# A change to a kernel

A Trainium2 kernel in Tile for eight cores. Each change is traced through the code before it is run; then its result is given, and at the end why.

## The inputs

From the reference program:

~~~python
D_MODEL = 1024
BATCH = 1
SEQ = 1024
DEPTH = 1
DEC_BATCH = 1
DEC_SEQ = 1024
PAST_LEN = 128
ATT_HEADS = 8
HEAD_DIM = 64
ATT_WIDTH = ATT_HEADS * HEAD_DIM
SSM_WIDTH = D_MODEL - ATT_WIDTH
SSM_GROUP_CH = 16
SSM_GROUPS = SSM_WIDTH // SSM_GROUP_CH
SSM_STATE = 64
MIX_WIDTH = ATT_WIDTH + SSM_WIDTH
IN_COLS = 3 * ATT_WIDTH + SSM_WIDTH
D_FF = 4 * D_MODEL
PLE_DIM = 256
NUM_BUCKETS = 32
REL_MAX_DISTANCE = 1024
DIL_WINDOWS = (128, 512, 2048)
DIL_RATES = (1, 4, 16)
DT_MIN = 0.001
DT_MAX = 0.1
RMS_EPS = 1e-6
NEG_INF = -1e30
kernel_name = 'hybrid_s5_dilated_attention_encoder'
_first_inputs = setup_float32
_narrow_inputs = setup_float32
~~~

The reference program's inputs, by name, type and shape, before any split over the cores:

~~~text
x_prompt: bfloat16 [1, 1024, 1024]
x_sample: bfloat16 [1, 1024, 1024]
p_prompt: bfloat16 [1, 1, 1024, 256]
p_sample: bfloat16 [1, 1, 1024, 256]
rel_bias: bfloat16 [32, 8]
g_mix: bfloat16 [1, 1024]
w_in: bfloat16 [1, 1024, 2048]
ssm_a_re: bfloat16 [1, 2, 32, 64]
ssm_a_im: bfloat16 [1, 2, 32, 64]
ssm_log_dt: bfloat16 [1, 2, 32]
ssm_b_re: bfloat16 [1, 2, 32, 64, 16]
ssm_b_im: bfloat16 [1, 2, 32, 64, 16]
ssm_c_re: bfloat16 [1, 2, 32, 16, 64]
ssm_c_im: bfloat16 [1, 2, 32, 16, 64]
ssm_d: bfloat16 [1, 32, 16]
w_glu: bfloat16 [1, 512, 512]
b_glu: bfloat16 [1, 512]
g_att_out: bfloat16 [1, 512]
g_ssm_out: bfloat16 [1, 512]
w_out: bfloat16 [1, 1024, 1024]
g_mlp: bfloat16 [1, 1024]
w_mlp1: bfloat16 [1, 1024, 4096]
w_mlp2: bfloat16 [1, 4096, 1024]
g_ple: bfloat16 [1, 1024]
w_ple_gate: bfloat16 [1, 1024, 1024]
w_ple_proj: bfloat16 [1, 256, 1024]
g_final: bfloat16 [1024]
~~~

## The kernel

This version passes the check below. Parts that the changes do not touch are left out, as marked.

~~~python
import math
import numpy as np
import ml_dtypes
from concourse import bass, mybir
BF = mybir.dt.bfloat16
F32 = mybir.dt.float32
ACTF = mybir.ActivationFunctionType
ALU = mybir.AluOpType
AX = mybir.AxisListType
NEG = -30000.0
EPS = 1e-6
TWO_PI = 6.283185
J4 = ("core_b", "hbm")
LS = 896
def input_shard_spec():
    return {
        "rel_bias": (None, J4),
        "ssm_a_re": (None, None, J4, None),
        "ssm_a_im": (None, None, J4, None),
        "ssm_log_dt": (None, None, J4),
        "ssm_b_re": (None, None, J4, None, None),
        "ssm_b_im": (None, None, J4, None, None),
        "ssm_c_re": (None, None, J4, None, None),
        "ssm_c_im": (None, None, J4, None, None),
        "ssm_d": (None, J4, None),
    }
def _bucket(delta):
    n = -delta
    ret = np.where(n < 0, 16, 0)
    n = np.abs(n)
    nf = np.maximum(n, 1).astype(np.float32)
    large = 8 + (np.log(nf / np.float32(8)) / np.float32(math.log(128.0)) * np.float32(8)).astype(np.int32)
    large = np.minimum(large, 15)
    return ret + np.where(n < 8, n, large)
def _bias_tables():
    dls, stats = [], []
    for sgn in (1, -1):
        dl = sgn * (np.arange(384) - 191)
        dls.append(dl)
        stats.append(np.where(np.abs(dl) <= 64, 0.0, NEG))
        dl = sgn * 4 * (np.arange(512) - 255)
        mult = (np.abs(dl) <= 256).astype(np.float64) + (dl % 16 == 0)
        dls.append(dl)
        stats.append(np.where(mult > 0, np.log(np.maximum(mult, 1.0)), NEG))
    dl = np.concatenate(dls)
    st = np.concatenate(stats).astype(np.float32)
    oh = (np.arange(32)[:, None] == _bucket(dl)[None, :]).astype(np.float32)
    return oh, np.stack([st, st])
def kernel(tc, ins, outs):
    nc = tc.nc
    bf16 = ml_dtypes.bfloat16
    groups = [list(range(8))]
    pid = nc.partition_id()
    jj = pid % 4
    cb = np.zeros((128, 128 * 3 + 32 + 1), np.float32)
    cb[:, 0:128] = np.eye(128)
# ... lines 57 to 68 left out
    LT = oh.shape[1]
# ... lines 70 to 73 left out
    d_vec = nc.dram_tensor("bias_vec", [2, LT], BF)
    from contextlib import ExitStack
    es = ExitStack()
    pool = es.enter_context(tc.sbuf_pool(name="main", bufs=1))
    psum = es.enter_context(tc.psum_pool(name="ps", bufs=5))
    def sb(name, shape, dt, off):
        return pool.tile(shape, dt, name=name, offset=off)
    def ps(name, shape=(128, 512), dt=F32):
        return psum.tile(list(shape), dt, name=name, tag="ps")
    def ps2(name):
        return psum.tile([128, 512], F32, name=name, tag="ps2", bufs=3)
    K = 1024
    w1 = [None] * 8
    wo = sb("wo", [128, 8, 1024], BF, 64 * K)
    wp = sb("wp", [128, 2, 1024], BF, 96 * K)
    wgl = sb("wgl", [128, 4, 512], BF, 100 * K)
# ... lines 90 to 92 left out
    small = 105 * K + 512
    xown = sb("xown", [128, 2, 1024], BF, 107 * K)
    rec_g = sb("rec_g", [128, 8, 128], BF, 111 * K)
    rec_a = sb("rec_a", [128, 8, 128], BF, 113 * K)
    AB = 115 * K
# ... lines 98 to 130 left out
    SC = 48 * K
# ... lines 132 to 137 left out
    SP = mybir.EngineType.SP
    spo = tc.manual_schedule(engines={SP})
    spo.__enter__()
    xin2 = [sb(f"xin{q}", [128, 2, 1024], BF, 24 * K + q * 4 * K) for q in range(4)]
    nc.sync.dma_start(out=c_b[:], in_=d_cb[:, :])
    for q in range(4):
        nc.sync.dma_start(out=xin2[q][:], in_=xpc[:, 2 * q:2 * q + 2, :], cond=(pid < 4))
    for q in (0, 1, -1, 3, 2):
        if q < 0:
            for u in range(4):
                nc.sync.dma_start(out=xin2[u][:], in_=xqc[:, 2 * u:2 * u + 2, :], cond=(pid >= 4))
            continue
        nc.sync.dma_start(out=wi[:, :, q * 128:(q + 1) * 128], in_=wiv[:, :, bass.ds(jj * 128 + q * 512, 128)])
    so = [small]
    def sm(name, shape, dt):
        n = 1
        for s in shape[1:]:
            n *= s
        b = n * (2 if dt == BF else 4)
        b = (b + 31) // 32 * 32
        t = sb(name, shape, dt, so[0])
        so[0] += b
        assert so[0] <= 107 * K
        return t
    po = [80 * K]
    def pr(name, shape, dt):
        n = 1
        for s in shape[1:]:
            n *= s
        b = n * (2 if dt == BF else 4)
        b = (b + 31) // 32 * 32
        t = sb(name, shape, dt, po[0])
        po[0] += b
        assert po[0] <= 94 * K, po[0]
        return t
    c_f = pr("c_f", [128, 328], F32)
    kvt = c_f[:, 0:72]
# ... lines 175 to 205 left out
    nc.gpsimd.memset(ceps[:], EPS)
    def rstd(dst, ss, scale, eps):
        nc.gpsimd.tensor_scalar(out=dst, in0=ss, scalar1=scale, scalar2=eps, op0=ALU.mult, op1=ALU.add)
        nc.gpsimd.tensor_tensor(out=dst, in0=dst, in1=cneg[:], op=ALU.pow)
    def load_w1(ks, eng=None):
        w1v = ins["w_mlp1"][0].rearrange("(k p) n -> p k n", p=128)
        for k in ks:
            w1[k] = sb(f"w1_{k}", [128, 4096], BF, 8 * K * k)
            (eng or nc.sync).dma_start(out=w1[k][:], in_=w1v[:, k, :])
    EN = mybir.EngineType
    mix = tc.manual_schedule(engines={EN.PE, EN.DVE, EN.Activation, EN.Pool})
    mix.__enter__()
    MAGIC = 12582912.0
    sl = [slice(0, 512), slice(512, 1024)]
    def tt(o_, a, b, op):
        nc.vector.tensor_tensor(out=o_, in0=a, in1=b, op=op)
    def frac(x, tmp, wr):
        nc.vector.tensor_scalar(out=tmp, in0=x, scalar1=MAGIC, scalar2=MAGIC, op0=ALU.add, op1=ALU.subtract)
        nc.vector.tensor_tensor(out=wr, in0=x, in1=tmp, op=ALU.subtract)
    halfpi = pr("halfpi", [128, 1], F32)
# ... lines 226 to 235 left out
    def xt(t):
        return xin2[t // 2][:, t % 2, :]
    def sq(t):
        jk = pool.tile([128, 1024], BF, name="jk", offset=junk_off)
        if t in (3, 5):
            nc.vector.tensor_tensor_reduce(out=jk[:], in0=xt(t), in1=xt(t), scale=1.0, scalar=0.0, op0=ALU.mult,
                                           op1=ALU.add, accum_out=ssx[:, t:t + 1])
        else:
            nc.scalar.activation(out=jk[:], in_=xt(t), func=ACTF.Square, accum_out=ssx[:, t:t + 1])
        rstd(rsx[:, t:t + 1], ssx[:, t:t + 1], 1.0 / 1024, EPS)
    def xs(t):
        xsl[t] = pool.tile([128, 1024], BF, name="xs", offset=xsc_off, bufs=2)
        nc.vector.tensor_scalar(out=xsl[t][:], in0=xt(t), scalar1=rsx[:, t:t + 1], scalar2=None, op0=ALU.mult)
        pxl[t] = ps("px", (128, 8, 128), BF)
        for k in range(8):
            nc.tensor.transpose(pxl[t][:, k, :], xsl[t][:, k * 128:(k + 1) * 128], ident)
    def ev(t, act):
        (nc.scalar.copy if act else nc.vector.tensor_copy)(xT[:, :, t * 128:(t + 1) * 128], pxl[t][:])
    dtc = pr("dtc", [8, 2], F32)
    pa = pr("pa", [8, 4, 128], F32)
# ... lines 256 to 304 left out
        for i, P in enumerate((Pre, Pim)):
# ... lines 306 to 326 left out
    def biasvec():
        for c0 in range(0, LT, 512):
            n = min(512, LT - c0)
            pb = ps("pb")
            nc.tensor.matmul(pb[0:2, 0:n], lhsT=rb[:], rhs=oht[:, c0:c0 + n], start=True, stop=True)
            nc.vector.tensor_tensor(out=bvec[:, c0:c0 + n], in0=pb[0:2, 0:n], in1=stt[:, c0:c0 + n], op=ALU.add)
    gmx = sm("gmx", [128, 8], F32)
    def gains():
        pg = ps("pg", (128, 1024), BF)
        nc.tensor.transpose(pg[:, 0:8], growm[:], ident[0:8, 0:8])
        nc.vector.tensor_copy(gmx[:], pg[:, 0:8])
    def wfold(ks):
        for k in ks:
            nc.vector.tensor_scalar(out=wi[:, k, :], in0=wi[:, k, :], scalar1=gmx[:, k:k + 1], scalar2=None, op0=ALU.mult)
# ... lines 341 to 378 left out
    def hankel(h, off, dims):
        base = d_vec[h, off:off + 1]
        return bass.AP(base.tensor, base.offset, dims)
    for h in range(2):
        for s, dst in ((0, brev), (1, biasT)):
# ... lines 384 to 400 left out
    load_w1((0, 1, 2))
    def zmm(q, hf, nat=False):
        pz = ps("pz")
        for k in range(8):
# ... lines 405 to 421 left out
    def drain(*gs):
        for g in gs:
            for _ in g:
                pass
# ... lines 426 to 434 left out
        def Pb(P):
            return P[:, d * 4:(d + 1) * 4, sx].rearrange("p q s -> p s q").unsqueeze(3).to_broadcast([128, 8, 4, 16])
        def Bb(i):
            return bb[:, i, d * 4:(d + 1) * 4, :].unsqueeze(1).to_broadcast([128, 8, 4, 16])
# ... lines 439 to 469 left out
        def Pc(P):
            return P[:, d * 4:(d + 1) * 4, :].unsqueeze(3).to_broadcast([128, 4, 9, 16])
        def Cc(ri):
            return Csb[:, d * 2 + ri].unsqueeze(2).to_broadcast([128, 4, 9, 16])
        tv = [ca_t[d][:, i, :].rearrange("p (q s h) -> p q s h", q=4, s=9) for i in range(4)]
        for i, (P, ri) in enumerate(((Pre, 0), (Pim, 1), (Pim, 0), (Pre, 1))):
            nc.gpsimd.tensor_tensor(out=tv[i], in0=Pc(P), in1=Cc(ri), op=ALU.mult)
    def CA(d):
        tv = [ca_t[d][:, i, :].rearrange("p (q s h) -> p q s h", q=4, s=9) for i in range(4)]
        for g in range(2):
            r = slice(64 * g, 64 * g + 64)
            tt(CAbd[r, d, 0, :, :, g, :], tv[0][r], tv[1][r], ALU.subtract)
            nc.vector.scalar_tensor_tensor(
                out=CAbd[r, d, 1, :, :, g, :].rearrange("p q s h -> p (q s) h"),
                in0=tv[2][r].rearrange("p q s h -> p (q s) h"), scalar=-1.0,
                in1=tv[3][r].rearrange("p q s h -> p (q s) h"), op0=ALU.mult, op1=ALU.subtract)
    BAT = sb("BAT", [128, 2, 2, 8, 128], BF, SC)
    Bp0 = pr("Bp0", [128, 2, 2, 128], BF)
    def bat(d):
        nc.gpsimd.tensor_copy(Bp0[:, d], BAbd[:, d, :, 0 if d == 0 else 7].rearrange("p r a b c -> p r (a b c)"))
        for ri in range(2):
            pt = ps("pt", (128, 8, 128), BF)
            for s in range(8):
                nc.tensor.transpose(pt[:, s, :], BAbd[:, d, ri, s].rearrange("p a b c -> p (a b c)"), ident)
                if s % 2:
                    yield
            nc.scalar.copy(BAT[:, d, ri], pt[:])
    sinT = sb("sinT", [128, 8, 128], BF, sin_off)
    cosT = sb("cosT", [128, 8, 128], BF, 94 * K)
    nc.scalar.activation(out=sinT[:], in_=e_f[:], func=ACTF.Sin, scale=TWO_PI)
    nc.scalar.activation(out=e_f[:], in_=e_f[:], func=ACTF.Abs)
    nc.scalar.activation(out=cosT[:], in_=e_f[:], func=ACTF.Sin, scale=-TWO_PI, bias=halfpi[:])
    Xsb = sb("Xsb", [128, 2, 8, 128], BF, xsb_off)
    def chunk():
        psx = [ps(f"psx{p}") for p in range(4)]
        for d in range(2):
            for ri in range(2):
                c0 = (d * 2 + ri) * 128
                for t in range(8):
                    for p in range(4):
                        rr = slice(32 * p, 32 * p + 32)
                        nc.tensor.matmul(psx[p][:, c0:c0 + 128], lhsT=BAT[rr, d, ri, 7 - t, :],
                                         rhs=uT[rr, t * 128:(t + 1) * 128], start=(t == 0), stop=(t == 7),
                                         tile_position=(32 * p, 0))
        CA(0)
        for p in range(4):
            v = psx[p][:].rearrange("p (a b) -> p a b", a=4)
            cp = nc.scalar.copy if p < 2 else nc.vector.tensor_copy
            cp(Xsb[:, :, p, :], v[:, 0:2, :])
            cp(Xsb[:, :, 4 + p, :], v[:, 2:4, 127::-1])
        CA(1)
    def cls(t, r, a=None):
        v = t.rearrange("p (m r) -> p r m", r=4)[:, r, :]
        return v if a is None else v[:, a * 128:(a + 1) * 128]
    def win(i):
        return max(0, 128 * i - 64), min(1024, 128 * i + 192)
    UN = [(0, 0), (0, 7)] + [(0, i) for i in range(1, 7)] + [(1, i) for i in range(8)]
    R1 = sb("R1", [65, 1024], BF, xin_off + 5 * K)
    def wid(u):
        return 192 if u in ((0, 0), (0, 7)) else 256
    def spair(h, n):
        Q, Kt = (qA, kA) if h == 0 else (qB, kB)
        mc = 64 if h == 0 else 0
        pS = ps2("pS")
        for e in range(2):
            kd, i = UN[2 * n + e]
            w = wid((kd, i))
            if kd == 0:
                w0, w1_ = win(i)
                nc.tensor.matmul(pS[:, 256 * e:256 * e + w], lhsT=Q[:, 128 * i:128 * i + 128], rhs=Kt[:, w0:w1_],
                                 start=True, stop=True)
            else:
                nc.tensor.matmul(pS[:, 256 * e:256 * e + w], lhsT=cls(Q[:], i // 2, i % 2), rhs=cls(Kt[:], i // 2),
                                 start=True, stop=True)
        for e in range(2):
            kd, i = UN[2 * n + e]
            w = wid((kd, i))
            a0 = (win(i)[0] - (128 * i - 64)) if kd == 0 else 384 - 128 * (i % 2)
            js = pool.tile([128, 256], BF, name="js", offset=junk_off, bufs=2)
            nc.vector.tensor_tensor_reduce(out=js[:, 0:w], in0=pS[:, 256 * e:256 * e + w], in1=biasS[:, h, a0:a0 + w],
                                           scale=1.0, scalar=-1e30, op0=ALU.add, op1=ALU.max,
                                           accum_out=mst[:, 8 * kd + i, mc:mc + 1])
    def rows(h):
        Q = qA if h == 0 else qB
        ms, pr_ = (slice(0, 65), slice(64, 65)) if h == 0 else (slice(0, 1), slice(0, 1))
        pr4s = []
        for b in range(2):
            pr1 = ps("pr1")
            for i in range(4):
                nc.tensor.matmul(pr1[ms, i * 128:i * 128 + 128], lhsT=mst[:, 4 * b + i, ms], rhs=nident, start=True, stop=True)
            nc.scalar.copy(R1[pr_, sl[b]], pr1[pr_, :])
        for b in range(2):
            pr4 = ps("pr4")
            pr4s.append(pr4)
            for i in range(4):
                nc.tensor.matmul(pr4[ms, i * 128:i * 128 + 128], lhsT=mst[:, 8 + 4 * b + i, ms], rhs=nident, start=True, stop=True)
        for b in range(2):
            tt(Q[pr_, :].rearrange("p (m r) -> p r m", r=4)[:, 2 * b:2 * b + 2],
# ... lines 568 to 574 left out
    def vlay():
        for V in (V1, V2):
            pv = ps("pv", (128, 8, 128), BF)
            for i in range(8):
                src = vT[:, i * 128:(i + 1) * 128] if V is V1 else cls(vT[:], i // 2, i % 2)
                nc.tensor.transpose(pv[:, i, :], src, ident)
                if i % 4 == 3:
                    yield
            nc.vector.tensor_copy(V[:, :, 0, 0:64], pv[:, :, 0:64])
            nc.scalar.copy(V[:, :, 1, 64:128], pv[:, :, 64:128])
    dumm = sm("dumm", [128, 1], F32)
    def preload(f):
        nc.scalar.activation(out=dumm[:], in_=ceps[:], func=f)
    def take(g, n):
        for _ in range(n):
            if next(g, None) is None and False:
                break
    def chain(*gs):
        for g in gs:
            yield from g
    fill = chain(bat(0), bat(1), zmm(3, 0), zmm(3, 1), zmm(2, 0, True), zmm(2, 1, True), vlay())
    for n in range(8):
        spair(0, n)
# ... lines 598 to 603 left out
    drain(fill)
    preload(ACTF.Exp)
    chunk()
    PT_off = AB + 10 * K
    pocp = sb("pocp", [128, 2, 512], F32, AB)
    rD = sb("rD", [128, 1024], F32, AB + 14 * K)
    pO = {}
    def tpair(h, n):
        Q, Kt = (qA, kA) if h == 0 else (qB, kB)
        pT = ps2("pT")
        for e in range(2):
            kd, i = UN[2 * n + e]
            w = wid((kd, i))
            o_ = pT[:, 256 * e:256 * e + w]
            if kd == 0:
                w0, w1_ = win(i)
                a0 = w0 - (128 * i - 64)
                nc.tensor.matmul(o_, lhsT=Kt[:, 128 * i:128 * i + 128], rhs=Q[:, w0:w1_], start=True, stop=False)
            else:
                a0 = 384 - 128 * (i % 2)
                nc.tensor.matmul(o_, lhsT=cls(Kt[:], i // 2, i % 2), rhs=cls(Q[:], i // 2), start=True, stop=False)
            nc.tensor.matmul(o_, lhsT=jrev, rhs=biasT[:, h, a0:a0 + w], start=False, stop=True)
        w = wid(UN[2 * n])
        PT = pool.tile([128, 2, 256], BF, name="PT", offset=PT_off, bufs=4)
        nc.scalar.activation(out=PT[:, :, 0:w], in_=pT[:].rearrange("p (e c) -> p e c", e=2)[:, :, 0:w], func=ACTF.Exp)
        return PT
    def opair(h, n, PT):
        po_ = pO[h]
        for e in range(2):
            kd, i = UN[2 * n + e]
            w = wid((kd, i))
            if kd == 1:
                r = i // 2
                oc = (r % 2) * 256
                nc.tensor.matmul(po_[r // 2][:, oc:oc + 256], lhsT=V2[:, i, h, :], rhs=PT[:, e, :],
                                 start=(i % 4 == 0), stop=False, skip_group_check=True)
            else:
                w0, w1_ = win(i)
                pv_ = PT[:, e, 0:w].rearrange("p (m r) -> p r m", r=4)
                for b in range(2):
                    nc.tensor.matmul(po_[b][:].rearrange("p (r m) -> p r m", r=2)[:, :, w0 // 4:w1_ // 4],
                                     lhsT=V1[:, i, h, :], rhs=pv_[:, 2 * b:2 * b + 2], start=False, stop=(i == 7 and n == 0),
                                     skip_group_check=True)
    ORD = [4, 5, 6, 7, 1, 2, 3, 0]
    def att(h, at=-1, hook=None):
        pO[h] = [ps(f"po{h}{b}") for b in range(2)]
        prev = []
        for q_, n in enumerate(ORD):
            if q_ == at:
                hook()
            prev.append((n, tpair(h, n)))
            if len(prev) > 2:
                opair(h, *prev.pop(0))
        for x_ in prev:
            opair(h, *x_)
    pkt = {}
    def mk_pk():
        pk = pkt[0] = ps("pk")
        for p in range(4):
            for d in range(2):
                i0 = 0 if d == 0 else 1
                for ri in range(2):
                    nc.tensor.matmul(pk[32 * p:32 * p + 32, d * 256:(d + 1) * 256],
                                     lhsT=Bp0[:, d, ri, 32 * p:32 * p + 32],
                                     rhs=CAbd[:, d, ri, p, i0:i0 + 8].rearrange("p s a b -> p (s a b)"),
                                     start=(ri == 0), stop=(ri == 1), tile_position=(0, 32 * p))
    att(0, 5, mk_pk)
    for b in range(2):
        nc.scalar.copy(pocp[:, b, :], pO[0][b][:])
    lam = sb("lam", [128, 8, 128], F32, lam_off)
    nc.gpsimd.tensor_copy(lam[:], lam8[:].unsqueeze(2).to_broadcast([128, 8, 128]))
# ... lines 675 to 688 left out
    def lamscan(ri):
        nc.vector.tensor_tensor_scan(out=Gt[:, ri, :], data0=lamf, data1=Zt[:, ri, :], initial=0.0,
                                     op0=ALU.mult, op1=ALU.add)
    tt(r1[:], X0, cf_, ALU.mult)
    tt(r2[:], X1, sf_, ALU.mult)
    tt(Zt[:, 0, :], r1[:], r2[:], ALU.add)
    lamscan(0)
    nc.vector.tensor_copy(dcolf[:], dcol[:])
# ... lines 697 to 699 left out
    pkv = pkt[0][:].rearrange("p (d s q) -> p d s q", d=2, s=8)
    tt(dg[:], dg[:], pkv[:, 0, 0, :], ALU.add)
    tt(KTc[:, 7, :], dg[:], pkv[:, 1, 7, :], ALU.add)
    nc.vector.tensor_copy(KTc[:, 8:15, :], pkv[:, 0, 1:8, :])
    nc.vector.tensor_copy(KTc[:, 0:7, :], pkv[:, 1, 0:7, :])
    for p in range(4):
        r = slice(32 * p, 32 * p + 32)
        nc.gpsimd.tensor_copy(KTbd[r, :, 32 * p:32 * p + 32], KTc[r])
    H = Xsb
    nc.gpsimd.memset(H[:, :, 0:4, 0:1], 0.0)
    nc.gpsimd.memset(H[:, :, 4:8, 127:128], 0.0)
    tt(Zt[:, 1, :], r3[:], r4[:], ALU.subtract)
    lamscan(1)
    def v8(x):
        return x.rearrange("p (a b) -> p a b", a=8)
    for ri in range(2):
        a_, b_ = (r1, r2) if ri == 0 else (r3, r4)
        tt(a_[:], Gt[:, 0, :], cf_ if ri == 0 else sf_, ALU.mult)
        tt(b_[:], Gt[:, 1, :], sf_ if ri == 0 else cf_, ALU.mult)
        op = ALU.subtract if ri == 0 else ALU.add
        tt(H[:, ri, 0:4, 1:128], v8(a_[:])[:, 0:4, 0:127], v8(b_[:])[:, 0:4, 0:127], op)
        tt(H[:, ri, 4:8, 126::-1], v8(a_[:])[:, 4:8, 0:127], v8(b_[:])[:, 4:8, 0:127], op)
    pg2 = ps("pg2", (128, 1024), BF)
    nc.tensor.transpose(pg2[:, 0:28], grow[:], ident[0:28, 0:28])
    nc.vector.tensor_copy(gcol[:, 8:36], pg2[:, 0:28])
    nc.vector.tensor_scalar(out=bgh[:], in0=gcol[:, 32:36], scalar1=0.5, scalar2=None, op0=ALU.mult)
    att(1)
    preload(ACTF.Gelu_apprx_tanh)
    py = [ps(f"py{i}") for i in range(2)]
    for b in range(2):
        for n, dl in enumerate([0] + [x for x in range(-7, 8) if x != 0]):
            lo = max(4 * b, dl, 0)
            hi = min(4 * b + 4, 8 + dl, 8)
            if lo >= hi:
                continue
            nc.tensor.matmul(py[b][:, (lo - 4 * b) * 128:(hi - 4 * b) * 128], lhsT=KTbd[:, 7 + dl, :],
                             rhs=uT[:, (lo - dl) * 128:(hi - dl) * 128], start=(n == 0), stop=False,
                             skip_group_check=True)
    for t in range(8):
        for d in range(2):
            idx = t + 1 if d == 0 else t
            for ri in range(2):
                for p in range(4):
                    nc.tensor.matmul(py[t // 4][32 * p:32 * p + 32, (t % 4) * 128:(t % 4) * 128 + 128],
                                     lhsT=CAbd[:, d, ri, p, idx].rearrange("p a b -> p (a b)"),
                                     rhs=H[:, ri, d * 4 + p, :], start=False, stop=(d == 1 and ri == 1),
                                     tile_position=(0, 32 * p), skip_group_check=True)
    def nat(x, b):
        return x.rearrange("p (th tm c) -> p tm th c", th=2, tm=4)[:, 2 * b:2 * b + 2]
    def rmv(x):
        return x.rearrange("p (tm c th) -> p tm th c", tm=2, th=2)
    hs = [(slice(0, 64), slice(64, 128)), (slice(64, 128), slice(0, 64))]
    src = [[pocp[:, 0, :], pocp[:, 1, :]], [pO[1][0][:], pO[1][1][:]]]
    asend = sb("asend", [128, 8, 128], BF, asend_off)
    av = asend[:].rearrange("p t c -> p (t c)")
    for h in range(2):
        nr, dr = hs[h]
        for b in range(2):
            nc.vector.reciprocal(nat(rD[nr, :], b), rmv(src[h][b][dr, :]))
        for b in range(2):
            tt(nat(av[nr, :], b), rmv(src[h][b][nr, :]), nat(rD[nr, :], b), ALU.mult)
    gsend = sb("gsend", [128, 8, 128], BF, gsend_off)
    for b in range(2):
        nc.scalar.activation(out=gsend[:].rearrange("p t c -> p (t c)")[:, sl[b]], in_=py[b][:], func=ACTF.Gelu_apprx_tanh)
    pT_ = sb("pT_", [128, 2, 2, 128], BF, 80 * K)
    ppl = sb("ppl", [128, 2, 1024], BF, AB + 83 * K)
    pq = psum.tile([128, 4, 128], BF, name="pq", tag="ps2", bufs=3)
    for s in range(2):
        for k in range(2):
            nc.tensor.transpose(pq[:, s * 2 + k, :], pown[:, s, k * 128:(k + 1) * 128], ident)
    nc.scalar.copy(pT_[:].rearrange("p a b c -> p (a b) c"), pq[:])
    for s in range(2):
        for c in range(2):
            pp2 = ps2("pp2")
            for k in range(2):
                nc.tensor.matmul(pp2[:], lhsT=pT_[:, s, k, :], rhs=wp[:, k, c * 512:(c + 1) * 512], start=(k == 0), stop=(k == 1))
            nc.scalar.mul(ppl[:, s, sl[c]], pp2[:], 0.5)
    load_w1((5, 6, 4, 3))
    with tc.collective(replica_groups=groups, shared_outs=[rec_a[:], rec_g[:]], sems=2) as cc:
        s0, s1 = cc.sems
        i0 = cc.remote_dma_broadcast_einops(rec_a[:], asend[:], remote_sem=s0, rearrange="R P S F -> S P R F")
        i1 = cc.remote_dma_broadcast_einops(rec_g[:], gsend[:], remote_sem=s1, rearrange="R P S F -> S P R F")
        cc.wait_inc(s0, i0, acquire=[rec_a[:]])
        cc.wait_inc(s1, i1, acquire=[rec_g[:]])
    load_w1((7,), nc.gpsimd)
    w2 = sb("w2", [128, 32, 1024], BF, AB)
    w2v = ins["w_mlp2"][0].rearrange("(k p) n -> p k n", p=128)
    for i in range(8):
        nc.gpsimd.dma_start(out=w2[:, i * 4:(i + 1) * 4, :], in_=w2v[:, i * 4:(i + 1) * 4, :])
    wg = sb("wg", [128, 8, 1024], BF, 80 * K)
    wgv = ins["w_ple_gate"][0].rearrange("(k p) n -> p k n", p=128)
    o = AB + 64 * K
    hres = sb("hres", [128, 2, 1024], F32, o); o += 8 * K
    sT = sb("sT", [128, 4, 256], BF, o); o += 2 * K
    th_off = o; o += 1 * K
    fT = sb("fT", [128, 8, 256], BF, o); o += 4 * K
    hbf = sb("hbf", [128, 2, 1024], BF, o); o += 4 * K
    o += 4 * K
    gfin = sb("gfin", [128, 1024], BF, o); o += 2 * K
    sqa = sb("sqa", [128, 8, 128], BF, 98 * K)
    rl_off = AB + 72 * K
    assert o <= 212800, o
    hT = sb("hT", [128, 32, 256], BF, 64 * K)
    gat = [sb(f"gat{i}", [128, 8, 1024], BF, 16 * K * i) for i in range(2)]
    nc.sync.dma_start(out=gfin[:], in_=ins["g_final"].rearrange("(o d) -> o d", o=1).to_broadcast([128, 1024]))
    for k in range(8):
        nc.vector.tensor_scalar(out=wo[:, k, :], in0=wo[:, k, :], scalar1=gcol[:, 24 + k:25 + k], scalar2=None, op0=ALU.mult)
    rm = sm("rm", [128, 2], F32)
    rm2 = sm("rm2", [128, 2], F32)
    rp = sm("rp", [128, 2], F32)
    rf = sm("rf", [128, 2], F32)
    sse = sm("sse", [128, 16], F32)
    rr4 = sm("rr4", [128, 4], F32)
    rgv = rec_g[:].rearrange("p (s j) c -> p j s c", s=2)
    tt(sqa[:], rec_a[:], rec_a[:], ALU.mult)
    pss = ps("pss")
    for s in range(2):
        for k in range(4):
            nc.tensor.matmul(pss[:, s:s + 1], lhsT=sqa[:, 4 * s + k, :], rhs=ones, start=(k == 0), stop=(k == 3))
    for m in range(4):
        pgl = ps2("pgl")
        for k in range(4):
            nc.tensor.matmul(pgl[:, 0:256].rearrange("p (s c) -> p s c", s=2), lhsT=wgl[:, k, m * 128:(m + 1) * 128],
                             rhs=rgv[:, k], start=(k == 0), stop=(k == 3))
        th = pool.tile([128, 256], BF, name="th", offset=th_off, bufs=2)
        nc.scalar.activation(out=th[:], in_=pgl[:, 0:256], func=ACTF.Tanh, scale=0.5, bias=bgh[:, m:m + 1])
        nc.vector.scalar_tensor_tensor(out=sT[:, m, :].rearrange("p (s c) -> p s c", s=2),
                                       in0=th[:].rearrange("p (s c) -> p s c", s=2), scalar=1.0,
                                       in1=rgv[:, m], op0=ALU.add, op1=ALU.mult)
    sqs = sb("sqs", [128, 4, 256], BF, 96 * K)
    tt(sqs[:], sT[:], sT[:], ALU.mult)
    pat_ = {}
    def watt(s):
        for c in range(2):
            pat_[s, c] = ps("pa_")
            for k in range(4):
                nc.tensor.matmul(pat_[s, c][:], lhsT=rec_a[:, 4 * s + k, :], rhs=wo[:, k, c * 512:(c + 1) * 512], start=(k == 0), stop=(k == 3))
    watt(0)
    for s in range(2):
        for k in range(4):
            nc.tensor.matmul(pss[:, 2 + s:3 + s], lhsT=sqs[:, k, s * 128:(s + 1) * 128], rhs=ones, start=(k == 0), stop=(k == 3))
    nc.vector.tensor_scalar(out=rr4[:, 0:2], in0=pss[:, 0:2], scalar1=1.0 / 512, scalar2=EPS, op0=ALU.mult, op1=ALU.add)
    nc.vector.tensor_scalar(out=rr4[:, 2:4], in0=pss[:, 2:4], scalar1=1.0 / 512, scalar2=4 * EPS, op0=ALU.mult, op1=ALU.add)
    nc.gpsimd.tensor_tensor(out=rr4[:], in0=rr4[:], in1=cneg[:].to_broadcast([128, 4]), op=ALU.pow)
    watt(1)
    def att_ev(s):
        for c in range(2):
            nc.vector.scalar_tensor_tensor(out=hres[:, s, sl[c]], in0=pat_[s, c][:], scalar=rr4[:, s:s + 1], in1=xown[:, s, sl[c]],
                                           op0=ALU.mult, op1=ALU.add)
    def halves(s, c, gc, dst, q):
        nc.scalar.copy(hbf[:, s, sl[c]], hres[:, s, sl[c]])
        def tr():
            ph = ps("ph", (128, 4, 128), BF)
            for k in range(4):
                nc.tensor.transpose(ph[:, k, :], hbf[:, s, (4 * c + k) * 128:(4 * c + k + 1) * 128], ident)
            g = gcol[:, gc + 4 * c:gc + 4 * c + 4].unsqueeze(2).to_broadcast([128, 4, 128])
            tt(dst[:, 4 * c:4 * c + 4, s * 128:(s + 1) * 128], ph[:], g, ALU.mult)
            sqr(s, c, q)
        return tr
    def sqr(s, c, q):
        jk = pool.tile([128, 512], BF, name="jk2", offset=AB + 73 * K)
        nc.scalar.activation(out=jk[:], in_=hres[:, s, sl[c]], func=ACTF.Square, accum_out=sse[:, q + 2 * s + c:q + 2 * s + c + 1])
    def rms(dst, s, q):
        nc.gpsimd.tensor_tensor(out=dst, in0=sse[:, q + 2 * s:q + 2 * s + 1], in1=sse[:, q + 2 * s + 1:q + 2 * s + 2], op=ALU.add)
        rstd(dst, dst, 1.0 / 1024, EPS)
    att_ev(0)
    pend = []
    for s in range(2):
        for c in range(2):
            pb_ = ps2("pb_")
            for k in range(4):
                nc.tensor.matmul(pb_[:], lhsT=sT[:, k, s * 128:(s + 1) * 128], rhs=wo[:, 4 + k, c * 512:(c + 1) * 512], start=(k == 0), stop=(k == 3))
            nc.vector.scalar_tensor_tensor(out=hres[:, s, sl[c]], in0=pb_[:], scalar=rr4[:, 2 + s:3 + s], in1=hres[:, s, sl[c]],
                                           op0=ALU.mult, op1=ALU.add)
            pend.append(halves(s, c, 8, fT, 0))
            if len(pend) > 1:
                pend.pop(0)()
        if s == 0:
            att_ev(1)
    pend.pop(0)()
    for s in range(2):
        rms(rm[:, s:s + 1], s, 0)
        nc.gpsimd.tensor_tensor(out=rm2[:, s:s + 1], in0=rm[:, s:s + 1], in1=rm[:, s:s + 1], op=ALU.mult)
    for i in range(2):
        nc.gpsimd.dma_start(out=wg[:, i * 4:(i + 1) * 4, :], in_=wgv[:, i * 4:(i + 1) * 4, :])
    for m in range(16):
        pm = ps("pm")
        for u in range(2):
            for k in range(8):
                nc.tensor.matmul(pm[:, u * 256:(u + 1) * 256], lhsT=w1[k][:, (2 * m + u) * 128:(2 * m + u + 1) * 128],
                                 rhs=fT[:, k, :], start=(k == 0), stop=(k == 7))
        rl = pool.tile([128, 512], BF, name="rl", offset=rl_off, bufs=2)
        nc.scalar.activation(out=rl[:], in_=pm[:], func=ACTF.Relu)
        tt(hT[:, 2 * m:2 * m + 2, :].rearrange("p a b -> p (a b)"), rl[:], rl[:], ALU.mult)
    eT = sb("eT", [128, 8, 256], BF, AB + 75 * K)
    obf = sb("obf", [128, 2, 1024], BF, 48 * K)
    pend = []
    def mlp2(s, c):
        p2 = ps("p2")
        for k in range(32):
            nc.tensor.matmul(p2[:], lhsT=hT[:, k, s * 128:(s + 1) * 128], rhs=w2[:, k, c * 512:(c + 1) * 512],
                             start=(k == 0), stop=(k == 31))
            if k == 9 and pend:
                pend.pop(0)()
        nc.vector.scalar_tensor_tensor(out=hres[:, s, sl[c]], in0=p2[:], scalar=rm2[:, s:s + 1], in1=hres[:, s, sl[c]],
                                       op0=ALU.mult, op1=ALU.add)
        pend.append(halves(s, c, 16, eT, 4))
    def rpl(s):
        rms(rp[:, s:s + 1], s, 4)
        nc.gpsimd.tensor_scalar(out=rp[:, s:s + 1], in0=rp[:, s:s + 1], scalar1=0.5, scalar2=None, op0=ALU.mult)
    pes = {}
    def gmm(s, c, ks):
        if ks[0] == 0:
            pes[s, c] = ps2("pe_")
        for k in ks:
            nc.tensor.matmul(pes[s, c][:], lhsT=eT[:, k, s * 128:(s + 1) * 128], rhs=wg[:, k, c * 512:(c + 1) * 512],
                             start=(k == 0), stop=(k == 7))
    def gev(s, c):
        tg = pool.tile([128, 512], BF, name="tg", offset=rl_off, bufs=2)
        nc.scalar.activation(out=tg[:], in_=pes[s, c][:], func=ACTF.Tanh, scale=rp[:, s:s + 1])
        tg2 = pool.tile([128, 512], BF, name="tg2", offset=AB + 74 * K)
        nc.vector.scalar_tensor_tensor(out=tg2[:], in0=tg[:], scalar=1.0, in1=ppl[:, s, sl[c]], op0=ALU.add, op1=ALU.mult)
        tt(hres[:, s, sl[c]], hres[:, s, sl[c]], tg2[:], ALU.add)
        sqr(s, c, 8)
    def final(s):
        rms(rf[:, s:s + 1], s, 8)
        for c in range(2):
            nc.vector.scalar_tensor_tensor(out=obf[:, s, sl[c]], in0=hres[:, s, sl[c]], scalar=rf[:, s:s + 1], in1=gfin[:, sl[c]], op0=ALU.mult, op1=ALU.mult)
    lo4, hi4 = (0, 1, 2, 3), (4, 5, 6, 7)
    with tc.collective(replica_groups=groups, shared_outs=[gat[0][:], gat[1][:]], sems=2) as cc:
        s0, s1 = cc.sems
        mlp2(0, 0)
        mlp2(0, 1)
        mlp2(1, 0)
        rpl(0)
        for c in range(2):
            gmm(0, c, lo4 + hi4)
            gev(0, c)
        final(0)
        i0 = cc.remote_dma_broadcast_einops(gat[0][:], obf[:, 0, :], remote_sem=s0, repeat="R P F -> S P R F")
        mlp2(1, 1)
        gmm(1, 0, lo4)
        gmm(1, 1, lo4)
        pend.pop(0)()
        rpl(1)
        cc.wait_inc(s0, i0, acquire=[gat[0][:]])
        nc.sync.dma_start(out=outs[0][0].rearrange("(c t) d -> c t d", t=8), in_=gat[0][:])
        for c in range(2):
            gmm(1, c, hi4)
            gev(1, c)
        final(1)
        i1 = cc.remote_dma_broadcast_einops(gat[1][:], obf[:, 1, :], remote_sem=s1, repeat="R P F -> S P R F")
        cc.wait_inc(s1, i1, acquire=[gat[1][:]])
        nc.sync.dma_start(out=outs[1][0].rearrange("(c t) d -> c t d", t=8), in_=gat[1][:])
    mix.__exit__(None, None, None)
    spo.__exit__(None, None, None)
    es.close()
~~~

## The check

Each version is built for the chip and then run in the instruction-level simulator with its race detector on. The run must end, and the outputs must be finite and agree with the reference within bounds. A version can fail by a data race, a semaphore race, a deadlock, NaN or inf, wrong values, a read of memory that it has not written, or a refusal by the build. The simulator fills memory that was never written with NaN and refuses most reads of bytes that still belong to an earlier tile. Tile gives a tile its slot at its first write; tiles of one tag take their slots in the order in which the code first writes them, while other ready work may be reordered; a deadlock over slots is found when the kernel is built.

## Change 1, to the kernel above

~~~diff
--- before.py
+++ after.py
@@ -2,6 +2,7 @@
 import numpy as np
 import ml_dtypes
 from concourse import bass, mybir
+from concourse.libnrt import PhysicalAddress, get_dma_mask_from_physical, logical_to_physical_core_id
 BF = mybir.dt.bfloat16
 F32 = mybir.dt.float32
 ACTF = mybir.ActivationFunctionType
@@ -724,6 +725,18 @@
     nc.vector.tensor_copy(gcol[:, 8:36], pg2[:, 0:28])
     nc.vector.tensor_scalar(out=bgh[:], in0=gcol[:, 32:36], scalar1=0.5, scalar2=None, op0=ALU.mult)
     att(1)
+    def nat(x, b):
+        return x.rearrange("p (th tm c) -> p tm th c", th=2, tm=4)[:, 2 * b:2 * b + 2]
+    def rmv(x):
+        return x.rearrange("p (tm c th) -> p tm th c", tm=2, th=2)
+    hs = [(slice(0, 64), slice(64, 128)), (slice(64, 128), slice(0, 64))]
+    src = [[pocp[:, 0, :], pocp[:, 1, :]], [pO[1][0][:], pO[1][1][:]]]
+    for b in range(2):
+        for h in range(2):
+            nr, dr = hs[h]
+            nc.scalar.activation(out=nat(rD[nr, :], b), in_=rmv(src[h][b][dr, :]), func=ACTF.Ln)
+    for b in range(2):
+        nc.scalar.activation(out=nat(rD[:, :], b), in_=nat(rD[:, :], b), func=ACTF.Exp, scale=-1.0)
     preload(ACTF.Gelu_apprx_tanh)
     py = [ps(f"py{i}") for i in range(2)]
     for b in range(2):
@@ -744,19 +757,11 @@
                                      lhsT=CAbd[:, d, ri, p, idx].rearrange("p a b -> p (a b)"),
                                      rhs=H[:, ri, d * 4 + p, :], start=False, stop=(d == 1 and ri == 1),
                                      tile_position=(0, 32 * p), skip_group_check=True)
-    def nat(x, b):
-        return x.rearrange("p (th tm c) -> p tm th c", th=2, tm=4)[:, 2 * b:2 * b + 2]
-    def rmv(x):
-        return x.rearrange("p (tm c th) -> p tm th c", tm=2, th=2)
-    hs = [(slice(0, 64), slice(64, 128)), (slice(64, 128), slice(0, 64))]
-    src = [[pocp[:, 0, :], pocp[:, 1, :]], [pO[1][0][:], pO[1][1][:]]]
     asend = sb("asend", [128, 8, 128], BF, asend_off)
     av = asend[:].rearrange("p t c -> p (t c)")
-    for h in range(2):
-        nr, dr = hs[h]
-        for b in range(2):
-            nc.vector.reciprocal(nat(rD[nr, :], b), rmv(src[h][b][dr, :]))
-        for b in range(2):
+    for b in range(2):
+        for h in range(2):
+            nr, dr = hs[h]
             tt(nat(av[nr, :], b), rmv(src[h][b][nr, :]), nat(rD[nr, :], b), ALU.mult)
     gsend = sb("gsend", [128, 8, 128], BF, gsend_off)
     for b in range(2):
@@ -777,8 +782,8 @@
     load_w1((5, 6, 4, 3))
     with tc.collective(replica_groups=groups, shared_outs=[rec_a[:], rec_g[:]], sems=2) as cc:
         s0, s1 = cc.sems
+        i1 = cc.remote_dma_broadcast_einops(rec_g[:], gsend[:], remote_sem=s1, rearrange="R P S F -> S P R F")
         i0 = cc.remote_dma_broadcast_einops(rec_a[:], asend[:], remote_sem=s0, rearrange="R P S F -> S P R F")
-        i1 = cc.remote_dma_broadcast_einops(rec_g[:], gsend[:], remote_sem=s1, rearrange="R P S F -> S P R F")
         cc.wait_inc(s0, i0, acquire=[rec_a[:]])
         cc.wait_inc(s1, i1, acquire=[rec_g[:]])
     load_w1((7,), nc.gpsimd)
@@ -842,11 +847,14 @@
     nc.vector.tensor_scalar(out=rr4[:, 2:4], in0=pss[:, 2:4], scalar1=1.0 / 512, scalar2=4 * EPS, op0=ALU.mult, op1=ALU.add)
     nc.gpsimd.tensor_tensor(out=rr4[:], in0=rr4[:], in1=cneg[:].to_broadcast([128, 4]), op=ALU.pow)
     watt(1)
-    def att_ev(s):
-        for c in range(2):
-            nc.vector.scalar_tensor_tensor(out=hres[:, s, sl[c]], in0=pat_[s, c][:], scalar=rr4[:, s:s + 1], in1=xown[:, s, sl[c]],
-                                           op0=ALU.mult, op1=ALU.add)
-    def halves(s, c, gc, dst, q):
+    def att_ev(s, c):
+        if c == 0:
+            nc.vector.scalar_tensor_tensor(out=hres[:, s, sl[c]], in0=pat_[s, c][:], scalar=rr4[:, s:s + 1],
+                                           in1=xown[:, s, sl[c]], op0=ALU.mult, op1=ALU.add)
+        else:
+            nc.scalar.mul(hres[:, s, sl[c]], pat_[s, c][:], rr4[:, s:s + 1])
+            nc.gpsimd.tensor_tensor(out=hres[:, s, sl[c]], in0=hres[:, s, sl[c]], in1=xown[:, s, sl[c]], op=ALU.add)
+    def halves(s, c, gc, dst):
         nc.scalar.copy(hbf[:, s, sl[c]], hres[:, s, sl[c]])
         def tr():
             ph = ps("ph", (128, 4, 128), BF)
@@ -854,7 +862,6 @@
                 nc.tensor.transpose(ph[:, k, :], hbf[:, s, (4 * c + k) * 128:(4 * c + k + 1) * 128], ident)
             g = gcol[:, gc + 4 * c:gc + 4 * c + 4].unsqueeze(2).to_broadcast([128, 4, 128])
             tt(dst[:, 4 * c:4 * c + 4, s * 128:(s + 1) * 128], ph[:], g, ALU.mult)
-            sqr(s, c, q)
         return tr
     def sqr(s, c, q):
         jk = pool.tile([128, 512], BF, name="jk2", offset=AB + 73 * K)
@@ -862,35 +869,57 @@
     def rms(dst, s, q):
         nc.gpsimd.tensor_tensor(out=dst, in0=sse[:, q + 2 * s:q + 2 * s + 1], in1=sse[:, q + 2 * s + 1:q + 2 * s + 2], op=ALU.add)
         rstd(dst, dst, 1.0 / 1024, EPS)
-    att_ev(0)
-    pend = []
+    pbs = {}
+    def wssm(s, c):
+        pbs[s, c] = ps2("pb_")
+        for k in range(4):
+            nc.tensor.matmul(pbs[s, c][:], lhsT=sT[:, k, s * 128:(s + 1) * 128], rhs=wo[:, 4 + k, c * 512:(c + 1) * 512], start=(k == 0), stop=(k == 3))
+    def ssm_ev(s, c):
+        nc.vector.scalar_tensor_tensor(out=hres[:, s, sl[c]], in0=pbs[s, c][:], scalar=rr4[:, 2 + s:3 + s], in1=hres[:, s, sl[c]],
+                                       op0=ALU.mult, op1=ALU.add)
+        return halves(s, c, 8, fT)
+    pms = {}
+    def mlp1(m, ks):
+        if ks[0] == 0:
+            pms[m] = ps("pm")
+        for u in range(2):
+            for k in ks:
+                nc.tensor.matmul(pms[m][:, u * 256:(u + 1) * 256], lhsT=w1[k][:, (2 * m + u) * 128:(2 * m + u + 1) * 128],
+                                 rhs=fT[:, k, :], start=(u == 0 and k == 0), stop=(k == 7), skip_group_check=True)
+    def mlp1_ev(m):
+        rl = pool.tile([128, 512], BF, name="rl", offset=rl_off, bufs=2)
+        nc.scalar.activation(out=rl[:], in_=pms[m][:], func=ACTF.Relu)
+        tt(hT[:, 2 * m:2 * m + 2, :].rearrange("p a b -> p (a b)"), rl[:], rl[:], ALU.mult)
+    lo4, hi4 = (0, 1, 2, 3), (4, 5, 6, 7)
+    att_ev(0, 0)
+    att_ev(1, 0)
+    att_ev(0, 1)
+    att_ev(1, 1)
+    wssm(0, 0)
+    t00 = ssm_ev(0, 0)
+    wssm(1, 0)
+    t10 = ssm_ev(1, 0)
+    wssm(0, 1)
+    t00()
+    t01 = ssm_ev(0, 1)
+    wssm(1, 1)
+    t10()
+    t11 = ssm_ev(1, 1)
+    mlp1(0, lo4)
+    t01()
+    mlp1(1, lo4)
+    t11()
+    mlp1(2, lo4)
     for s in range(2):
         for c in range(2):
-            pb_ = ps2("pb_")
-            for k in range(4):
-                nc.tensor.matmul(pb_[:], lhsT=sT[:, k, s * 128:(s + 1) * 128], rhs=wo[:, 4 + k, c * 512:(c + 1) * 512], start=(k == 0), stop=(k == 3))
-            nc.vector.scalar_tensor_tensor(out=hres[:, s, sl[c]], in0=pb_[:], scalar=rr4[:, 2 + s:3 + s], in1=hres[:, s, sl[c]],
-                                           op0=ALU.mult, op1=ALU.add)
-            pend.append(halves(s, c, 8, fT, 0))
-            if len(pend) > 1:
-                pend.pop(0)()
-        if s == 0:
-            att_ev(1)
-    pend.pop(0)()
-    for s in range(2):
+            sqr(s, c, 0)
         rms(rm[:, s:s + 1], s, 0)
         nc.gpsimd.tensor_tensor(out=rm2[:, s:s + 1], in0=rm[:, s:s + 1], in1=rm[:, s:s + 1], op=ALU.mult)
     for i in range(2):
         nc.gpsimd.dma_start(out=wg[:, i * 4:(i + 1) * 4, :], in_=wgv[:, i * 4:(i + 1) * 4, :])
     for m in range(16):
-        pm = ps("pm")
-        for u in range(2):
-            for k in range(8):
-                nc.tensor.matmul(pm[:, u * 256:(u + 1) * 256], lhsT=w1[k][:, (2 * m + u) * 128:(2 * m + u + 1) * 128],
-                                 rhs=fT[:, k, :], start=(k == 0), stop=(k == 7))
-        rl = pool.tile([128, 512], BF, name="rl", offset=rl_off, bufs=2)
-        nc.scalar.activation(out=rl[:], in_=pm[:], func=ACTF.Relu)
-        tt(hT[:, 2 * m:2 * m + 2, :].rearrange("p a b -> p (a b)"), rl[:], rl[:], ALU.mult)
+        mlp1(m, hi4 if m < 3 else lo4 + hi4)
+        mlp1_ev(m)
     eT = sb("eT", [128, 8, 256], BF, AB + 75 * K)
     obf = sb("obf", [128, 2, 1024], BF, 48 * K)
     pend = []
@@ -903,7 +932,8 @@
                 pend.pop(0)()
         nc.vector.scalar_tensor_tensor(out=hres[:, s, sl[c]], in0=p2[:], scalar=rm2[:, s:s + 1], in1=hres[:, s, sl[c]],
                                        op0=ALU.mult, op1=ALU.add)
-        pend.append(halves(s, c, 16, eT, 4))
+        pend.append(halves(s, c, 16, eT))
+        sqr(s, c, 4)
     def rpl(s):
         rms(rp[:, s:s + 1], s, 4)
         nc.gpsimd.tensor_scalar(out=rp[:, s:s + 1], in0=rp[:, s:s + 1], scalar1=0.5, scalar2=None, op0=ALU.mult)
@@ -914,43 +944,68 @@
         for k in ks:
             nc.tensor.matmul(pes[s, c][:], lhsT=eT[:, k, s * 128:(s + 1) * 128], rhs=wg[:, k, c * 512:(c + 1) * 512],
                              start=(k == 0), stop=(k == 7))
-    def gev(s, c):
-        tg = pool.tile([128, 512], BF, name="tg", offset=rl_off, bufs=2)
-        nc.scalar.activation(out=tg[:], in_=pes[s, c][:], func=ACTF.Tanh, scale=rp[:, s:s + 1])
+    hg = sb("hg", [128, 2, 1024], F32, 32 * K)
+    tgs = {}
+    def gtanh(s, c):
+        tgs[s, c] = pool.tile([128, 512], BF, name="tg", offset=rl_off, bufs=2)
+        nc.scalar.activation(out=tgs[s, c][:], in_=pes[s, c][:], func=ACTF.Tanh, scale=rp[:, s:s + 1])
+    def gadd(s, c):
         tg2 = pool.tile([128, 512], BF, name="tg2", offset=AB + 74 * K)
-        nc.vector.scalar_tensor_tensor(out=tg2[:], in0=tg[:], scalar=1.0, in1=ppl[:, s, sl[c]], op0=ALU.add, op1=ALU.mult)
+        nc.vector.scalar_tensor_tensor(out=tg2[:], in0=tgs[s, c][:], scalar=1.0, in1=ppl[:, s, sl[c]], op0=ALU.add, op1=ALU.mult)
         tt(hres[:, s, sl[c]], hres[:, s, sl[c]], tg2[:], ALU.add)
         sqr(s, c, 8)
     def final(s):
         rms(rf[:, s:s + 1], s, 8)
         for c in range(2):
-            nc.vector.scalar_tensor_tensor(out=obf[:, s, sl[c]], in0=hres[:, s, sl[c]], scalar=rf[:, s:s + 1], in1=gfin[:, sl[c]], op0=ALU.mult, op1=ALU.mult)
-    lo4, hi4 = (0, 1, 2, 3), (4, 5, 6, 7)
+            tt(hg[:, s, sl[c]], hres[:, s, sl[c]], gfin[:, sl[c]], ALU.mult)
+        nc.scalar.mul(obf[:, s, sl[0]], hg[:, s, sl[0]], rf[:, s:s + 1])
+        nc.vector.tensor_scalar(out=obf[:, s, sl[1]], in0=hg[:, s, sl[1]], scalar1=rf[:, s:s + 1], scalar2=None, op0=ALU.mult)
+    def on_root(fn):
+        for arm in tc.SwitchCoreId([EN.Pool]):
+            base = arm.logical - arm.logical % 8
+            phys = [logical_to_physical_core_id(base + r, arm.node_id_4) for r in range(8)]
+            fn(arm, phys)
+    def send(s):
+        def f(arm, phys):
+            r = arm.logical % 8
+            pa = PhysicalAddress.from_phys(phys[0], node_id=arm.node_id_4)
+            cc.remote_dma(gat[s][:, r, :], obf[:, s, :], remote_sem=cc.sems[s], pid=pa.pnc, routing_id=pa.rid,
+                          dma_engine_mask=get_dma_mask_from_physical(phys[r], phys[0]))
+        on_root(f)
+    def recv(s):
+        def f(arm, phys):
+            if arm.logical % 8 == 0:
+                n = sum(get_dma_mask_from_physical(p, phys[0]).bit_count() for p in phys)
+                cc.wait_inc(cc.sems[s], n, acquire=[gat[s][:]])
+        on_root(f)
+        nc.sync.dma_start(out=outs[s][0].rearrange("(c t) d -> c t d", t=8), in_=gat[s][:], cond=(pid < 1))
     with tc.collective(replica_groups=groups, shared_outs=[gat[0][:], gat[1][:]], sems=2) as cc:
-        s0, s1 = cc.sems
         mlp2(0, 0)
         mlp2(0, 1)
         mlp2(1, 0)
         rpl(0)
         for c in range(2):
             gmm(0, c, lo4 + hi4)
-            gev(0, c)
+            gtanh(0, c)
+        for c in range(2):
+            gadd(0, c)
         final(0)
-        i0 = cc.remote_dma_broadcast_einops(gat[0][:], obf[:, 0, :], remote_sem=s0, repeat="R P F -> S P R F")
+        send(0)
         mlp2(1, 1)
         gmm(1, 0, lo4)
-        gmm(1, 1, lo4)
+        gmm(1, 1, (0, 1))
         pend.pop(0)()
         rpl(1)
-        cc.wait_inc(s0, i0, acquire=[gat[0][:]])
-        nc.sync.dma_start(out=outs[0][0].rearrange("(c t) d -> c t d", t=8), in_=gat[0][:])
+        recv(0)
+        gmm(1, 1, (2, 3))
         for c in range(2):
             gmm(1, c, hi4)
-            gev(1, c)
+            gtanh(1, c)
+        for c in range(2):
+            gadd(1, c)
         final(1)
-        i1 = cc.remote_dma_broadcast_einops(gat[1][:], obf[:, 1, :], remote_sem=s1, repeat="R P F -> S P R F")
-        cc.wait_inc(s1, i1, acquire=[gat[1][:]])
-        nc.sync.dma_start(out=outs[1][0].rearrange("(c t) d -> c t d", t=8), in_=gat[1][:])
+        send(1)
+        recv(1)
     mix.__exit__(None, None, None)
     spo.__exit__(None, None, None)
     es.close()
~~~

### Trace

1. The diff, in order:
   - Import of three address helpers.
   - `nat`, `rmv`, `hs`, `src` move ahead of `py`. ACT `Ln`, then in-place `Exp` with scale -1, fill `rD` instead of `reciprocal`.
   - The `av` product loop is now b outside h.
   - `i1` is issued before `i0`.
   - `att_ev(s, c)`: c=1 goes through ACT and Pool.
   - `halves` loses `sqr`. `wssm`, `ssm_ev`, `mlp1`, `mlp1_ev` replace the loops (tags ps, ps2, rl).
   - `mlp2` calls `sqr` itself.
   - New `hg` at 32K. `gev` is split into `gtanh` and `gadd` (tags tg, tg2, jk2).
   - `final` goes through `hg`.
   - The last broadcast becomes per-core `remote_dma` to core 0, a root-only wait, and stores with `cond=(pid < 1)`.

2. Ln/Exp. For h=0, `nr`=0:64 and `dr`=64:128; h=1 is the reverse, so four Ln calls write all 128 partitions of both b halves. The Exp over `rD[:, :]` then reads only written bytes. Shapes on both sides are [64,2,2,128]. ScalarE may read PSUM and write fp32 SBUF, and exp(-ln D) = 1/D, with D the quantity the old code inverted. Readers are the `tt(nat(av...` lines, and all 4 (b,h) pairs are covered.

3. Is `rD` written too early for its bytes? It spans AB+14K to AB+18K; `PT` ends at AB+14K and `pocp` at AB+4K. Some offsets near there are in left-out lines. If a tile read by the `py` matmuls lay there, Ln would wait on PE. Those matmuls take `uT`, `KTbd`, `CAbd`, `H` and two ps slots beside `pO[1]`'s two; none of them comes from an ACT instruction after Ln. No cycle is visible.

4. First collective. Each send keeps its own semaphore, count and source, and both sends precede both waits. Swapping issue order changes no count.

5. `att_ev`, c=1: ACT multiplies PSUM `pat_` by `rr4[:, s:s+1]` into SBUF; Pool adds `xown`, SBUF only, so the no-PSUM rule holds. `ssm_ev(0,1)` reads `hres` afterwards on DVE through a tracked dependency. The DVE and ACT reads are of different (s,c) tiles, hence different banks.

6. PSUM slots. Tag ps (5) in order: `pss`, four `pa_`, ph00, ph10, pm0, ph01, pm1, ph11, pm2, pm3. `pss` is read into `rr4` before ph00, and every `pa_` is evacuated by the four `att_ev`. At pm2 the live ones are pm0, pm1, perhaps ph11, and pm2: at most 4 or 5. pm3 follows the evacuation of pm0. Tag ps2 (3): the fourth `pb_` needs the first, which `ssm_ev(0, 0)` has read. Both close.

7. Split accumulation. `mlp1(0, lo4)` needs fT k=0..3 for both s; `t00()` and `t10()` precede it. `hi4` comes after `t01()` and `t11()`. The only `start` is u=0,k=0. As the Trainium skill's PSUM page says, that clears the bits of the whole 2 KiB bank over the written quadrants, here all four. u=1,k=0 therefore finds clear bits and overwrites, then k=1..7 add. A later k=4 adds to both halves, since other pm tiles are other banks. For m=15 the order u0 k0..7, u1 k0..7 works equally.

8. Scratch overlaps. `sT` is AB+72K to 74K; `jk2` is AB+73K to 74K; `rl` and `tg` slots are 72K and 73K. All `sqr(s, c, 0)` now come after the last `wssm`, and `rl` after those. `mlp1_ev` needs `jk2` finished, which is earlier on ACT.

9. Suspicion: `gtanh(0,0)` and `gtanh(0,1)` are both live, so they occupy 72K and 73K. Then `gadd(0,0)` calls `sqr`, whose `jk2` wants 73K, before `gadd(0,1)` has read its `tg`. Is that a clobber or a deadlock? A tile gets its bytes at first write, so `jk2` waits for release of that `tg`. ACT order: tanh00, tanh01, sqr00, sqr01. DVE order: stt00, add00, stt01, add01. sqr00 waits for stt01; stt01 needs tanh01 (before sqr00 on ACT) and the single `tg2`, released by add00 on DVE itself. Nothing DVE needs is behind sqr00. It stalls briefly and then runs. For s=1 the same order holds: the `mlp2(1,1)` `sqr` is already earlier on ACT. The before-version gives the mechanism a trip too: its `sqr(0, 0, 0)` wanted bytes of `sT` still to be read by code-later matmuls.

10. `mlp2` and `pend`: t00 runs within (0,1), t01 within (1,0), t10 within (1,1), t11 by the explicit pop. `gmm(0,...)` sees eT for s=0 in full; `gmm(1, c)` lo4 needs only t10. `gmm(1,1)` runs (0,1), (2,3), hi4: k=0 starts, k=7 stops, all 8 covered. `sqr(s, c, 4)` reads `hres` after the add that completes it and before `gadd` changes it. `rpl(1)` follows both s=1 squares.

11. `hg`: 2*1024*4 = 8192 bytes, 32K to 40K, which is `w1_4`'s area; `mlp1` is over by then. `gat` ends at 32K and `obf` starts at 48K. `final` multiplies by gain, then by `rf`: the same product. ACT writes c=0 and DVE c=1 of `obf`, and each send reads [128,1024] after both.

12. Sends. Core r writes `gat[s][:, r, :]`, disjoint slots with the same layout the store `"(c t) d -> c t d"` reads. The destination is `phys[0]`. On core 0 the wait is the sum over eight senders of the bit counts of the masks given to the sends; s=0 and s=1 have separate semaphores. If each engine in a mask posts one increment, only the full sum satisfies the wait, so no partial arrival can. The skill describes +1 per participating engine for DMA semaphores, but does not say how `remote_dma` counts. Other cores get no increment from these sends and do not wait for them.

13. Remote writes into core 0's `gat`, which lies over w1_0..w1_3: can a fast peer write before core 0 has finished MLP1? `gat` stays in `shared_outs` of the same collective, whose ready signals peers wait for; whether a single-destination send uses them is not printed.

14. Stores: `cond=(pid < 1)` leaves only core 0 writing `outs`, and core 0 acquired `gat[s]` in its arm beforehand. Elsewhere `gat` is unwritten but the store is off. Whether other cores' outputs are compared is not shown. Hang check: core 0's Pool wait in `recv(0)` needs peers' `send(0)`, which need nothing from core 0 past the collective entry.

15. Weighing: the arithmetic, PSUM bits, slots and orders hold. The riskiest printed access is `jk2` over the second `tg`, closed by DVE's order `gadd(0,0)`, `gadd(0,1)` with no dependency on `sqr`. What remains open is the root-only gather: its count, its ready handshake and the single writing core. No line printed contradicts it. The forecast is a pass, with the gather as the main doubt.

Verdict before the run: it passes the check (chance of passing: 69 in 100).

### Result

The version passed the check.

## Why change 1 passed

A near version read memory that it had not written, or went out of bounds:

~~~text
concourse.bass_interp.WorkerFailure: Worker process crashed during simulation: 2 (exit code 1), 4 (exit code 1), 7 (exit code 1)
Worker 2 raised RuntimeError: Attempt to read data for sbuf tensor gat0_1429 (id: 181) accessed memory that's potentially conflicting with
- w1_0_439 (line 81, id: 85)
- w1_1_441 (line 81, id: 86)
~~~

From that version to this one:

~~~diff
--- before.py
+++ after.py
@@ -979,5 +979,5 @@
                 cc.wait_inc(cc.sems[s], n, acquire=[gat[s][:]])
         on_root(f)
-        nc.sync.dma_start(out=outs[s][0].rearrange("(c t) d -> c t d", t=8), in_=gat[s][:])
+        nc.sync.dma_start(out=outs[s][0].rearrange("(c t) d -> c t d", t=8), in_=gat[s][:], cond=(pid < 1))
     with tc.collective(replica_groups=groups, shared_outs=[gat[0][:], gat[1][:]], sems=2) as cc:
         mlp2(0, 0)
~~~

The place most likely to break was the store of the gathered result. In the last collective, after the change, only core 0 receives anything: every core's `cc.remote_dma(gat[s][:, r, :], ...)` targets `phys[0]`, and only the arm with `arm.logical % 8 == 0` announces a count and acquires `gat[s]`. On the other seven cores no one writes `gat`, whose bytes still belong to MLP1's weights: `gat[0]` is 8*1024*2 = 16 KiB at offset 0, exactly `w1_0` and `w1_1` at 8 KiB each.

The store follows `on_root(f)`, so it stands in every core's program. `cond=(pid < 1)` turns it off everywhere but core 0, where the acquire makes it wait for the full count.

The near version differs only by lacking that condition. Workers 2, 4 and 7 crashed, and the printed error, from worker 2, names a read of `gat0_1429` conflicting with `w1_0_439` and `w1_1_441`: the unconditional store reading a buffer that this core never received. None of the listed workers is that of core 0. The rule comes from the check and the message: most reads of bytes that still belong to an earlier tile are refused. The kernel before the change needed no condition, because its broadcast delivered `gat` to every core and each core acquired it before storing.

On a chip. No chip run of this version is shown, and a pass in the simulator leaves that open.

The trace in hindsight. The forecast was right. Step 14 decided it: "Elsewhere `gat` is unwritten but the store is off" is exactly what the near version lacked.

One false statement, also in step 14: "core 0's Pool wait in `recv(0)`". `cc.wait_inc` by default executes nothing and holds no engine; it makes later uses of `gat[s]` on that core wait for the count. Step 12's "do not wait" for the other cores does stand, as far as the peers' sends go.

Step 15 ranked `jk2` over the second `tg` as the riskiest access, though the near version broke at the store. Step 13 left open whether the single-destination send uses the ready signals, and step 3 depended partly on left-out lines.

In the simulator the result settles step 12's count, step 13's early-write doubt and step 14's question about the other cores' outputs.

To carry over. When a broadcast to all cores becomes a gather to one, check every later read of the receive buffer on the cores that no longer receive, and find the condition that turns it off there.
